# A change to a kernel

A Trainium2 kernel in raw Bass. Each change is traced through the code before it is run; then its result is given, and at the end why.

## The inputs

From the reference program:

~~~python
D_MODEL = 2048
BATCH = 1
SEQ = 256
DEPTH = 1
DEC_BATCH = 8
DEC_SEQ = 4
PAST_LEN = 2048
PAGE_SIZE = 128
N_BRANCH = 3
BRANCH_W = 3 * D_MODEL // 8
DK_A = 128
DV_A = 128
H_A = BRANCH_W // DV_A
CONV_W = 4
CHUNK_A = 64
DK_B = 64
DV_B = 128
H_B = BRANCH_W // DV_B
GLA_RANK = 16
GLA_NORMALIZER = 16.0
CHUNK_B = 16
N_C = 64
H_C = BRANCH_W // N_C
DECAY_LORA = 64
AAA_LORA = 64
GATE_LORA = 128
GN_EPS = 64e-5
D_FF = 5504
NORM_EPS = 1e-6
QKV_A = 2 * H_A * DK_A + H_A * DV_A
A_COLS = (QKV_A, H_A * DV_A, H_A, H_A)
B_COLS = (H_B * DK_B, H_B * DK_B, H_B * DV_B, H_B * DV_B, GLA_RANK)
C_COLS = (BRANCH_W, BRANCH_W, BRANCH_W, DECAY_LORA, AAA_LORA, GATE_LORA)
N_A = sum(A_COLS)
N_B = sum(B_COLS)
N_CC = sum(C_COLS)
N_GATE = N_BRANCH * D_MODEL
IN_COLS = (N_A, N_B, N_CC, N_GATE)
N_IN = sum(IN_COLS)
kernel_name = 'hybrid_gdn_gla_rwkv7_macaron_step'
~~~

The reference program's inputs, by name, type and shape:

~~~text
x_prompt: float32 [1, 256, 2048]
x_sample: float32 [8, 4, 2048]
state_gdn: float32 [1, 8, 6, 128, 128]
state_gdn_conv: float32 [1, 8, 3, 2304]
state_gla: float32 [1, 8, 6, 64, 128]
state_rwkv: float32 [1, 8, 12, 64, 64]
state_rwkv_shift: float32 [1, 8, 1, 2560]
w_in: float32 [1, 2048, 14108]
conv_a: float32 [1, 4, 2304]
a_log: float32 [1, 6]
dt_bias: float32 [1, 6]
gdn_norm: float32 [1, 128]
gla_gk_up: float32 [1, 16, 384]
gla_gk_bias: float32 [1, 384]
gla_norm: float32 [1, 128]
rwkv_mu: float32 [1, 2560]
rwkv_w0: float32 [1, 768]
rwkv_w_up: float32 [1, 64, 768]
rwkv_a0: float32 [1, 768]
rwkv_a_up: float32 [1, 64, 768]
rwkv_g_up: float32 [1, 128, 768]
rwkv_k_k: float32 [1, 768]
rwkv_k_a: float32 [1, 768]
rwkv_r_k: float32 [1, 768]
rwkv_ln_w: float32 [1, 768]
rwkv_ln_b: float32 [1, 768]
w_branch: float32 [1, 3, 768, 2048]
w_out: float32 [1, 2048, 2048]
norm_ff1: float32 [1, 2048]
w_ff1_up: float32 [1, 2048, 11008]
w_ff1_down: float32 [1, 5504, 2048]
norm_mix: float32 [1, 2048]
norm_ff2: float32 [1, 2048]
w_ff2_up: float32 [1, 2048, 11008]
w_ff2_down: float32 [1, 5504, 2048]
norm_final: float32 [2048]
~~~

## The kernel

This version passes the check below. Parts that the changes do not touch are left out, as marked.

~~~python
import math
from contextlib import ExitStack
import concourse.bass as bass
from concourse import mybir
F32 = mybir.dt.float32
F32R = mybir.dt.float32r
ALU = mybir.AluOpType
ACT = mybir.ActivationFunctionType
ADD, SUB, MUL = ALU.add, ALU.subtract, ALU.mult
P = 128
D = 2048
KD = D // P
TP, NSEQ, TS = 256, 8, 4
NT = TP + NSEQ * TS
FF = 5504
FT = FF // P
HALVES = (22, 21)
BW = 768
BT = BW // P
RANK, DLORA = 16, 64
N_A, N_B, N_C = 3084, 2320, 2560
COL_BA, COL_B, COL_LOW, COL_C = 3072, N_A, N_A + 2304, N_A + N_B
COL_GATE = N_A + N_B + N_C
EPS = 1e-6
GN_EPS = 64e-5
CP, CS = 32, TS
BLOCKS = ((0, 128, CP), (128, 128, CP), (256, 32, CS))
GAP = 3
SEQW = TP + GAP
PW = SEQW + NSEQ * (TS + GAP)
CW = (TP // CP) * (CP + 1) + NSEQ * (CS + 1)
RING = 4
SLOT = 1024
AHEAD = 2
R_FF1, R_MIX, R_FF2, R_FIN, R_MU, R_W0, R_A0, R_KK, R_KA, R_RK, R_LNW, R_LNB, R_GDN, R_GLA = (
    0, 16, 32, 48, 64, 84, 90, 96, 102, 108, 114, 120, 126, 127)
R_BIAS = 72
def plan():
    ph = []
    def add(name, per_body, times, groups):
        ph.append(dict(name=name, n=per_body, times=times, groups=groups))
    def ff(f):
        for h, tiles in enumerate(HALVES):
            add(f"up{f}{h}", 8, tiles // 2, 2)
            if tiles % 2:
                add(f"up{f}{h}t", 4, 1, 1)
            add(f"down{f}{h}", tiles, 2, 4)
# ... lines 48 to 57 left out
    use, group = [0] * RING, 2
# ... lines 59 to 62 left out
        use = [u + p["times"] * c for u, c in zip(use, p["per"])]
        group += p["times"] * p["groups"]
    return {p["name"]: p for p in ph}
PLAN = plan()
ORDER = list(PLAN)
WOVEN = ("inA", "inB", "inBt", "gate")
WOVEN_SLOTS = [(name, it, s) for name in WOVEN for it in range(PLAN[name]["times"])
               for s in range(PLAN[name]["n"])]
GROUPS_A = PLAN["inB"]["group0"] - PLAN["inA"]["group0"]
GROUPS_B = PLAN["gate"]["group0"] - PLAN["inB"]["group0"]
GROUPS_G = PLAN["branch"]["group0"] - PLAN["gate"]["group0"]
def build(nc, i, o):
    ctx = ExitStack()
    with ctx:
        base = (nc.sbuf_base + 63) // 64 * 64
        class Map:
            def __init__(self, at, end):
                self.at, self.end = (at + 31) // 32 * 32, end
            def __call__(self, name, shape, dt=F32):
                t = nc.alloc_sbuf_tensor_at(name, shape, dt, offset=self.at)
                n = 4
                for s in shape[1:]:
                    n *= s
                self.at += (n + 31) // 32 * 32
                assert self.at <= self.end, (name, self.at, self.end)
                return t
        fixed = Map(base, nc.sbuf_usable_end)
        x = fixed("x", [P, KD, NT])
        xh = fixed("xh", [P, KD, NT], F32R)
# ... lines 92 to 98 left out
        par1 = fixed("par1", [P, P])
        par2 = fixed("par2", [P, 75])
        low = fixed("low", [P, 2, NT])
# ... lines 102 to 116 left out
        hidh = hid("hidh", [P, HALVES[0], NT], F32R)
        hidl = hid("hidl", [P, HALVES[0], NT], F32R)
# ... lines 119 to 123 left out
        YB, YA, YC = 0, BT, 2 * BT
        BRANCHES, Y_OF = (0, 2, 1), (YA, YC, YB)
# ... lines 126 to 131 left out
        work = tmp("work", [P, 2, NT])
        prodt = tmp("prodt", [P, 2, NT])
        sq = tmp("sq", [P, 2, NT])
        rstd = tmp("rstd", [P, NT])
        normed = tmp("normed", [P, 2, NT])
# ... lines 137 to 139 left out
        projA = nc.dram_tensor("projA", (P, 24, PW), F32, kind="Internal").ap()
        projB = nc.dram_tensor("projB", (P, 18, NT), F32, kind="Internal").ap()
        gatesD = nc.dram_tensor("gatesD", (P, 3, KD * NT), F32, kind="Internal").ap()
        ps = ctx.enter_context(nc.psum_tensor("ps", [P, 8, 512], F32))
        sems = {}
        def sem(name):
            if name not in sems:
                sems[name] = ctx.enter_context(nc.semaphore(name))
            return sems[name]
# ... lines 149 to 151 left out
        multiplied = [sem(f"multiplied{q}") for q in range(RING)]
        acc_empty = sem("acc_empty")
        gate_ready = sem("gate_ready")
# ... lines 155 to 162 left out
        def source(name, s, it):
# ... lines 164 to 182 left out
            return w_branch[:, n, 3 * r:3 * r + 3, bass.ds((2 * it + pair) * 256, 256)], 3
        def use(p, s, it):
            q = s % RING
            return it * p["per"][q] + (p["base"][q] + s // RING)
        def ahead(p, s, it):
            s += AHEAD
            if s < p["n"]:
                return s % RING, use(p, s, it)
            s -= p["n"]
            return s, it * p["per"][s] + (p["base"][s] + p["per"][s])
        def turns(eng, p, body, unrolled=False):
            if p["times"] == 1 or unrolled:
                for it in range(p["times"]):
                    body(it)
            else:
                with eng.Fori(0, p["times"]) as it:
                    body(it)
        LAST = ORDER[-1]
        NORMED = ("up00", "low", "up10")
        WOVEN_REST = 4 * len(WOVEN_SLOTS)
        woven = {}
        def woven_units(engine, units):
            at = woven.get(engine, 0)
            woven[engine] = min(at + units, WOVEN_REST)
            return [divmod(u, 4) for u in range(at, woven[engine])]
        def sp_program(sp):
# ... lines 209 to 211 left out
            for name in ORDER:
                p = PLAN[name]
                def body(it):
                    for s in range(p["n"]):
                        q = s % RING
                        src, kk = source(name, s, it)
                        if kk > 1 and len(src.shape) == 4:
                            dst = raw[:, q, :].rearrange("p (k c n) -> p k c n", k=kk, c=2)
                            parts = [(dst[:, :, c, :], src[:, :, c, :]) for c in range(2)]
                        elif kk == 1:
                            f, h = int(name[4]), int(name[5])
                            parts = [(raw[:, q, c:c + 512],
                                      w_down[f][:, h * HALVES[0] + s, bass.ds(it * 1024 + c, 512)])
                                     for c in (0, 512)]
                        else:
                            dst = raw[:, q, 0:kk * 256].rearrange("p (k n) -> p k n", k=kk)
                            parts = [(dst[:, a:b, :], src[:, a:b, :]) for a, b in ((kk // 2, kk), (0, kk // 2))]
                        sp.wait_ge(lo_ready[q], use(p, s, it) + 1)
                        for dst, src in parts:
                            sp.dma_start(dst, src).then_inc(landed[q], 16)
                        if name == "branch" and s % 6 == 3:
                            pair = s // 6
                            sp.wait_ge(sem("B_whole"), 1)
                            sp.wait_ge(sem("kept_stored"), 16 * (GROUPS_A + GROUPS_B + GROUPS_G))
                            sp.wait_ge(acc_empty, it * 6 + (p["group0"] + 3 * pair - 3))
                            sp.dma_start(gates[:, pair, :, :],
                                         gatesD[:, :, bass.ds(it * (4 * NT) + 2 * pair * NT, 2 * NT)]).then_inc(sem("gates_landed"), 16)
# ... lines 239 to 246 left out
        def pe_program(pe):
            def three(out, q, col, rh, rl, start, stop):
                w, wl = hi[:, q, col:col + P], lo[:, q, col:col + P]
                pe.matmul(out, w, rh, start=start, stop=False)
                pe.matmul(out, w, rl, start=False, stop=False)
                return pe.matmul(out, wl, rh, start=False, stop=stop)
            def phase(name):
# ... lines 254 to 256 left out
                def body(it):
                    for s in range(p["n"]):
                        q = s % RING
                        pe.wait_ge(lo_ready[q], use(p, s, it) + 2)
                        if down:
                            for m in range(8):
                                g = it * 4 + (p["group0"] + m // 2)
                                if s == 0 and m % 2 == 0:
                                    pe.wait_ge(acc_empty, g - 3)
                                mm = three(ps[:, m, 0:NT], q, m * P, hidh[:, s, :], hidl[:, s, :],
                                           s == 0, s == p["n"] - 1)
                            mm.then_inc(multiplied[q], 1)
                            continue
                        size = 2 if br else 4
                        g, r = s // size, s % size
                        G = it * p["groups"] + (p["group0"] + g)
                        if r == 0:
                            pe.wait_ge(acc_empty, G - 1)
                        if s < 4 and name in NORMED:
                            pe.wait_ge(sem("xn_ready"), KD * NORMED.index(name) + 4 * (s + 1))
                        if name == "out" and s < 4:
                            pe.wait_ge(sem("merged_ready"), 2 * s + 2)
                        if br:
                            y0 = Y_OF[g % 3] + 3 * r
                            if s < 6:
                                pe.wait_ge(sem("y_ready"), 3 * (s + 1))
                            for k in range(3):
                                for c in range(2):
                                    mm = three(ps[:, g % 2 * 2 + c, 0:NT], q, (2 * k + c) * P,
                                               yh[:, y0 + k, :], yl[:, y0 + k, :],
                                               r == 0 and k == 0, r == 1 and k == 2)
                        else:
                            for k in range(4):
                                for c in range(2):
                                    mm = three(ps[:, g % 2 * 2 + c, 0:NT], q,
                                               (2 * k + c) * P, xh[:, 4 * r + k, :], xl[:, 4 * r + k, :],
                                               r == 0 and k == 0, r == 3 and k == 3)
                        mm.then_inc(multiplied[q], 1)
                turns(pe, p, body)
            def weave(units):
                for j, k in woven_units("pe", units):
                    name, it, s = WOVEN_SLOTS[j]
                    p, q, r = PLAN[name], s % RING, s % 4
                    if k == 0 and r == 0:
                        pe.wait_ge(acc_empty, p["group0"] + it * p["groups"] + s // 4)
                    if k == 0:
                        pe.wait_ge(lo_ready[q], use(p, s, it) + 2)
                    for c in range(2):
                        mm = three(ps[:, 6 + c, 0:NT], q, (2 * k + c) * P, xh[:, 4 * r + k, :],
                                   xl[:, 4 * r + k, :], r == 0 and k == 0, r == 3 and k == 3)
                    if k == 3:
                        mm.then_inc(multiplied[q], 1)
            pe_setup(pe)
            for name in ORDER:
                if name in NORMED:
                    pe_norm(pe, NORMED.index(name))
                if name in WOVEN:
                    continue
                if name.startswith("down"):
# ... lines 316 to 323 left out
            for kq in range(4):
                for b, (t0, n, _) in enumerate(BLOCKS):
                    r = 3 * kq + b
                    pe.wait_ge(sem("final_ready"), 4 * (kq + 1))
                    if r >= 4:
                        pe.wait_ge(sem("rows_out"), r - 3)
# ... lines 330 to 333 left out
        def hidden_before(name):
            f, h = int(name[4]), int(name[5])
            return f * FT + (HALVES[0] if h == 0 else FT)
        def pe_setup(pe):
            for q in range(RING):
                pe.nop().then_inc(multiplied[q], 1)
            pe.wait_ge(sem("consts"), 1)
            pe.wait_ge(sem("prow_landed"), PROWS * 16)
            pe.transpose(ps[:, 0, 0:P], prow[:, 0, :], ident[:, :])
            pe.transpose(ps[:, 1, 0:75], prow[0:75, 1, :], ident[0:75, 0:75]).then_inc(sem("par_turned"), 1)
            pe.wait_ge(sem("x_landed"), 48)
            for b, (t0, n, _) in enumerate(BLOCKS):
                for kq in range(4):
                    r = 4 * b + kq
                    if r >= 4:
                        pe.wait_ge(sem("x_copied"), r - 3)
                    for k in range(4):
                        mm = pe.transpose(ps[:, 2 + r % 4, k * P:k * P + n],
                                          xrow[0:n, b, (4 * kq + k) * P:(4 * kq + k + 1) * P],
                                          ident[0:n, 0:n])
                    mm.then_inc(sem("x_turned"), 1)
        def pe_norm(pe, n):
            for k in range(KD):
                pe.wait_ge(sem("sq_ready"), n * KD + k + 1)
                pe.matmul(ps[:, 7, 0:NT], ones[:, :], sq[:, k % 2, :], start=k == 0,
                          stop=k == KD - 1).then_inc(sem("sq_used"), 1)
        def act_program(act):
            def split(place):
                q, u = place
                act.wait_ge(landed[q], (u + 1) * 32)
                act.wait_ge(multiplied[q], u + 1)
                act.activation(hi[:, q, :], raw[:, q, :], ACT.Copy).then_inc(hi_ready[q], 1)
            def phase(name):
                p = PLAN[name]
                size = {"up": 4, "do": p["n"], "br": 2}.get(name[0:2], 4)
                def body(it):
                    for s in range(p["n"]):
                        q = s % RING
                        if not (name == LAST and it == 1 and s + AHEAD >= p["n"]):
                            split(ahead(p, s, it))
                        if (s + 1) % size:
                            continue
                        g = s // size
                        G = it * p["groups"] + (p["group0"] + g)
                        if name.startswith("up"):
                            act.wait_ge(multiplied[q], use(p, s, it) + 2)
                            act.activation(work[:, 0, :], ps[:, g % 2 * 2, 0:NT],
                                           ACT.Silu).then_inc(gate_ready, 1)
                            act.wait_ge(acc_empty, G + 1)
                            m = HALVES[int(name[3])] - 1 if name.endswith("t") else it * 2 + g
                            act.activation(hidh[:, bass.ds(m, 1), :], prodt[:, 0:1, :],
                                           ACT.Copy).then_inc(hid_hi, 1)
                        if name == "branch" and g % 3 == 0:
                            act.wait_ge(sem("gates_landed"), it * 32 + 16 * (g // 3 + 1))
                            gg = gates[:, g // 3, :, :]
                            act.activation(gg, gg, ACT.Sigmoid).then_inc(gate_ready, 1)
                        if name == "branch" and g % 3 == 2:
                            act.wait_ge(sem("gated"), it * 4 + 2 * (g // 3 + 1))
                            pair = bass.ds((it * 2 + g // 3) * 2, 2)
                            act.activation(xh[:, pair, :], merged[:, pair, :], ACT.Copy).then_inc(sem("merged_hi"), 1)
                turns(act, p, body, name == LAST)
            def weave(units):
                for j, k in woven_units("act", units):
                    name, it, s = WOVEN_SLOTS[j]
                    p, q = PLAN[name], s % RING
                    if k == 0:
                        split(ahead(p, s, it))
                    if k < 3 or s % 4 < 3:
                        continue
                    g = it * p["groups"] + s // 4
                    G = p["group0"] + g
                    n = G - PLAN["inA"]["group0"]
                    act.wait_ge(multiplied[q], use(p, s, it) + 2)
                    if n:
                        act.wait_ge(sem("kept_stored"), 16 * n)
                    else:
                        act.wait_ge(sem("consts"), 2)
                    if name == "inA":
                        act.activation(kept[:, :, GAP:SEQW], ps[:, 6:8, 0:TP], ACT.Copy)
                        act.activation(kept[:, :, SEQW:PW].rearrange("p c (b t) -> p c b t", t=GAP + TS)[:, :, :, GAP:],
                                       ps[:, 6:8, TP:NT].rearrange("p c (b t) -> p c b t", t=TS),
                                       ACT.Copy).then_inc(acc_empty, 1)
                        dst, src = projA[:, 2 * g:2 * g + 2, :], kept[:, :, :]
                    else:
                        act.activation(kept[:, :, 0:NT], ps[:, 6:8, 0:NT], ACT.Copy).then_inc(acc_empty, 1)
                        m = n - GROUPS_A
                        dst = (projB[:, 2 * m:2 * m + 2, :] if name != "gate" else
                               gatesD[:, g // 8, g % 8 * 2 * NT:(g % 8 * 2 + 2) * NT].rearrange("p (c t) -> p c t", c=2))
                        src = kept[:, :, 0:NT]
                    act.wait_ge(acc_empty, G + 1)
                    act.dma_start(dst, src).then_inc(sem("kept_stored"), 16)
            act_setup(act)
# ... lines 426 to 441 left out
        def act_split(act, src, dst, n, done):
            for k in range(n):
                act.activation(dst[:, k, :], src[:, k, :], ACT.Copy).then_inc(done, 1)
        def act_setup(act):
            pass
        def act_norm(act, n):
            groups = (2, PLAN["low"]["group0"], PLAN["up10"]["group0"],
                      PLAN[LAST]["group0"] + 8)[n]
            act.wait_ge(acc_empty, groups)
            if n == 0:
                act.wait_ge(sem("x_copied"), 12)
            for k in range(KD):
                if n or k > 1:
                    act.wait_ge(sem("sq_used"), n * KD + k - 1)
                act.activation(sq[:, k % 2, :], x[:, k, :], ACT.Square).then_inc(sem("sq_ready"), 1)
            act.wait_ge(sem("ms_ready"), n + 1)
            act.activation(rstd[:, :], rstd[:, :], ACT.Sqrt).then_inc(sem("root_ready"), 1)
            if n == 3:
                return
            for k in range(KD):
                act.wait_ge(sem("normed_ready"), n * KD + k + 1)
                act.activation(xh[:, k, :], normed[:, k % 2, :], ACT.Copy).then_inc(sem("xn_hi"), 1)
        def dve_program(dve):
            def split(place):
                q, u = place
                dve.wait_ge(hi_ready[q], u + 1)
                dve.tensor_tensor(lo[:, q, :], raw[:, q, :], hi[:, q, :].bitcast(F32),
                                  SUB).then_inc(lo_ready[q], 1)
            def phase(name):
                p = PLAN[name]
                size = {"up": 4, "do": p["n"], "br": 2}.get(name[0:2], 4)
                def body(it):
                    for s in range(p["n"]):
# ... lines 475 to 480 left out
                        G = it * p["groups"] + (p["group0"] + g)
                        if name.startswith("up"):
                            f, h = int(name[2]), int(name[3])
                            m = HALVES[h] - 1 if name.endswith("t") else it * 2 + g
                            F = f * FT + h * HALVES[0] + m
                            dve.wait_ge(multiplied[q], use(p, s, it) + 2)
                            dve.wait_ge(gate_ready, F + (KD // 2 * f + 1))
                            dve.tensor_tensor(prodt[:, 0, :], work[:, 0, :], ps[:, g % 2 * 2 + 1, 0:NT],
                                              MUL).then_inc(acc_empty, 1)
                            dve.wait_ge(hid_hi, F + 1)
                            dve.tensor_tensor(hidl[:, bass.ds(m, 1), :], prodt[:, 0:1, :],
                                              hidh[:, bass.ds(m, 1), :].bitcast(F32),
                                              SUB).then_inc(hid_lo, 1)
                        elif name.startswith("down"):
                            dve.wait_ge(multiplied[q], use(p, s, it) + 2)
                            for j in range(4):
                                xx = x[:, bass.ds(it * 8 + 2 * j, 2), :]
                                dve.scalar_tensor_tensor(xx, ps[:, 2 * j:2 * j + 2, 0:NT], 0.5, xx,
                                                         MUL, ADD).then_inc(acc_empty, 1)
                        elif name == "out":
                            dve.wait_ge(multiplied[q], use(p, s, it) + 2)
                            xx = x[:, bass.ds((it * 2 + g) * 2, 2), :]
                            dve.tensor_tensor(xx, ps[:, g % 2 * 2:g % 2 * 2 + 2, 0:NT], xx,
                                              ADD).then_inc(acc_empty, 1)
                        elif name == "low":
                            dve.wait_ge(multiplied[q], use(p, s, it) + 2)
                            dve.tensor_copy(low[:, :, :], ps[:, 0:2, 0:NT]).then_inc(acc_empty, 1)
                        elif name.startswith("in"):
                            m = (it * 2 + g) * 2
                            dve.wait_ge(multiplied[q], use(p, s, it) + 2)
                            b = g % 2 * 2
                            dve.tensor_copy(proj[:, bass.ds(m, 2), GAP:SEQW], ps[:, b:b + 2, 0:TP])
                            for c in range(2):
                                cp = dve.tensor_copy(
                                    proj[:, bass.ds(m + c, 1), SEQW:PW].rearrange(
                                        "p o (b t) -> p (o b) t", t=GAP + TS)[:, :, GAP:],
                                    ps[:, b + c, TP:NT].rearrange("p (b t) -> p b t", t=TS))
                            cp.then_inc(acc_empty, 1)
                        elif name == "branch":
                            n, m = g % 3, (it * 2 + g // 3) * 2
# ... lines 521 to 541 left out
            def weave(units):
                for j, k in woven_units("dve", units):
                    name, it, s = WOVEN_SLOTS[j]
                    if k == 3:
                        split(ahead(PLAN[name], s, it))
# ... lines 547 to 569 left out
        def dve_setup(dve):
            for q in range(RING):
                dve.nop().then_inc(lo_ready[q], 1)
            dve.wait_ge(sem("par_turned"), 1)
            dve.tensor_copy(par1[:, :], ps[:, 0, 0:P]).then_inc(acc_empty, 1)
            dve.tensor_copy(par2[:, :], ps[:, 1, 0:75]).then_inc(acc_empty, 1)
            for b, (t0, n, _) in enumerate(BLOCKS):
                for kq in range(4):
                    r = 4 * b + kq
                    dve.wait_ge(sem("x_turned"), r + 1)
                    dve.tensor_copy(x[:, 4 * kq:4 * kq + 4, t0:t0 + n],
                                    ps[:, 2 + r % 4, :].rearrange("p (k t) -> p k t", k=4)[:, :, 0:n]
                                    ).then_inc(sem("x_copied"), 1)
        def dve_norm(dve, n):
            dve.wait_ge(sem("sq_used"), KD * (n + 1))
            dve.tensor_scalar(rstd[:, :], ps[:, 7, 0:NT], 1.0 / D, EPS, MUL, ADD).then_inc(sem("ms_ready"), 1)
            dve.wait_ge(sem("root_ready"), n + 1)
            dve.reciprocal(rstd[:, :], rstd[:, :]).then_inc(sem("rstd_ready"), 1)
            dve.wait_ge(sem("rstd_ready"), n + 1)
            gain = (R_FF1, R_MIX, R_FF2, R_FIN)[n]
            for k in range(KD):
                if n == 3:
                    dve.scalar_tensor_tensor(x[:, k, :], x[:, k, :], par1[:, gain + k:gain + k + 1],
                                             rstd[:, :], MUL, MUL).then_inc(sem("final_ready"), 1)
                    continue
                if k > 1:
                    dve.wait_ge(sem("xn_ready"), n * KD + k - 1)
                dve.scalar_tensor_tensor(normed[:, k % 2, :], x[:, k, :], par1[:, gain + k:gain + k + 1],
                                         rstd[:, :], MUL, MUL).then_inc(sem("normed_ready"), 1)
                if k:
                    xn_low(dve, n, k - 1)
            if n < 3:
                xn_low(dve, n, KD - 1)
        def xn_low(dve, n, k):
            dve.wait_ge(sem("xn_hi"), n * KD + k + 1)
            dve.tensor_tensor(xl[:, k, :], normed[:, k % 2, :], xh[:, k, :].bitcast(F32),
                              SUB).then_inc(sem("xn_ready"), 1)
        class Steps:
            def __init__(self, eng, name):
                self.eng, self.name, self.n, self.done, self.needed = eng, name, 0, {}, {}
            def link(self, ins):
                self.n += 1
                ins.then_inc(sem(self.name), 1)
                self.eng.wait_ge(sem(self.name), self.n)
            def mark(self, ins, step):
                self.done[step] = self.done.get(step, 0) + 1
                ins.then_inc(sem(step), 1)
                if self.name != "pe_chain":
                    self.eng.wait_ge(sem(step), self.done[step])
            def need(self, step, by=1):
                self.needed[step] = self.needed.get(step, 0) + by
                self.eng.wait_ge(sem(step), self.needed[step])
        steps = {}
        def on(eng, name):
            if name not in steps:
                steps[name] = Steps(eng, name)
            return steps[name]
        y_c = y_at + YC * NT * 4
        y_a = y_at + YA * NT * 4
        proj = Map(arena0, y_c)("proj", [P, 24, PW])
        NEG = -math.exp(-0.5)
        def kind(b):
            t0, n, c = BLOCKS[b]
            return mk[b // 2], n, c, n // c, t0, (0, 4 * (CP + 1), 8 * (CP + 1))[b]
# ... lines 634 to 638 left out
        def recur_tiles(m, n, tag, ft, last):
            t = {}
            for k in ("m16", "off", "mt", "m2", "m2t", "tt"):
                t[k] = m(f"{k}{tag}", [P, 6, n])
            for k in last:
                t[k] = m(f"{k}{tag}", [P, 6, n])
            return t
        def maps_C(n, tag):
# ... lines 647 to 665 left out
            if n == P:
                t["s"] = m("sC", [P, 2, 3, P])
                t["so"] = f("soC", [P, 3, 64])
            else:
                t["sd"] = m("sdC", [P, NSEQ, P])
                t["s0"] = m("s0C", [P, NSEQ, P])
                t["um"] = m("umC", [32, NSEQ, P])
# ... lines 673 to 690 left out
        psf = ps[:, :, :].rearrange("p a b -> p (a b)")
        def region(r, n, m, rows=None):
            rows = slice(0, n) if rows is None else rows
            return psf[rows, r * 1024:(r + 1) * 1024].rearrange("p (h t) -> p h t", t=P)[:, 0:6, 0:m]
        def cell(r, q, n, m):
            return ps[0:n, 2 * r + q // 4, q % 4 * P:q % 4 * P + m]
        def parity(r, par, n, m):
            return ps[0:n, 2 * r + par, :].rearrange("p (h t) -> p h t", t=P)[:, 0:3, 0:m]
        def bc(ap, axis, size):
            ap = ap.unsqueeze(axis)
            shape = list(ap.shape)
            shape[axis] = size
            return ap.to_broadcast(shape)
        SOLVE = {P: (2, 3, 3, 3, 2, 2, 2), 32: (1, 1, 1)}
        def pe_solve(pe, t, n, weave):
            e = on(pe, "pe_chain")
            units = iter(SOLVE[n])
            I = ident[0:n, 0:n]
# ... lines 709 to 713 left out
            def square(a, at, second=True):
                for q in range(6):
                    mm = pe.matmul(cell(0, q, n, n), t[at][0:n, q, :], t[a][0:n, q, :], start=True, stop=True)
                if second:
                    for q in range(6):
                        mm = pe.matmul(cell(1, q, n, n), t[a][0:n, q, :], t[at][0:n, q, :], start=True, stop=True)
                return mm
            def extend(a):
                for q in range(6):
                    mm = pe.matmul(cell(2, q, n, n), t[a][0:n, q, :], t["tt"][0:n, q, :], start=True, stop=True)
                return mm
# ... lines 725 to 754 left out
        def dve_solve(dve, t, n, weave):
            e = on(dve, "dve_chain")
            units = iter(SOLVE[n])
            T = lambda k: t[k][0:n, :, :]
# ... lines 759 to 791 left out
        U = dict(start=8, feat=6, hist=16, shift=80, lora=4, kk=6, prod=8, tok=2, wz=2, z=1, scz=0, sco=2, s0t=1, ssz=1, sso=3,
# ... lines 793 to 816 left out
            def load_sd(p):
                for par in range(2):
                    pool.dma_start(ts["sd"][64 * par:64 * par + 64, :, 64 * par:64 * par + 64],
                                   i["state_rwkv"][0, :, 2 * p + par].rearrange("b v k -> v b k")).then_inc(sem("C_sd"), 16)
# ... lines 821 to 988 left out
        def chunks(ap, c):
            return ap.rearrange("p h (j t) -> p h j t", t=c)
        def cums(cs, p0, b, tiles=3):
            _, n, c, nch, _, c0 = kind(b)
            v = cs[:, p0:p0 + tiles, c0:c0 + nch * (c + 1)].rearrange("p h (j t) -> p h j t", t=c + 1)
            rep = lambda k: v[:, :, :, k:k + 1].to_broadcast([P, tiles, nch, c])
            return v[:, :, :, 1:], v[:, :, :, 0:c], rep(c // 2), rep(c), v[:, :, :, c]
# ... lines 996 to 1054 left out
        def act_norm_tail(e, act, tag, sq_):
            e.need("fin_eps")
            e.link(act.activation(sq_[:, :, :], sq_[:, :, :], ACT.Ln))
            e.mark(act.activation(sq_[:, :, :], sq_[:, :, :], ACT.Exp, scale=-0.5), "fin_rs")
        def dve_mixC(dve, weave):
# ... lines 1060 to 1069 left out
            for k in range(20):
# ... lines 1071 to 1073 left out
                W = PW - GAP
# ... lines 1075 to 1107 left out
            for b in range(3):
# ... lines 1109 to 1113 left out
                for g in range(2):
                    p0 = 3 * g
                    inc, exc, mid, end, _ = cums(csC, p0, b)
                    C = lambda k: chunks(t[k][:, :, :], c)
                    A = lambda k: t[k][:, :, :]
# ... lines 1119 to 1160 left out
                    if n == P:
                        for j in range(nch):
                            u = slice(CP * j, CP * j + CP)
                            e.need("sc_z")
                            e.mark(dve.tensor_tensor(t["z"][u, :, :], ps[u, 0, 0:3 * P].rearrange("p (h t) -> p h t", t=P),
                                                     t["zb"][u, :, :], ADD), "sc_z_kept")
                            weave(U["scz"])
                            e.need("sc_os")
                            for par in range(2):
                                h = slice(64 * par, 64 * par + 64)
                                s = t["s"][h, g, :, h]
                                e.link(dve.tensor_tensor(s, s, t["pl"][h, :, j:j + 1].to_broadcast([64, 3, 64]), MUL))
                                ins = dve.tensor_tensor(s, ps[h, 4, 0:3 * P].rearrange("p (h t) -> p h t", t=P)[:, :, h], s, ADD)
                                if par:
                                    e.mark(ins, "sc_s_kept")
                                else:
# ... lines 1177 to 1224 left out
            Y = ybuf[:, YC:YC + 6, :]
# ... lines 1226 to 1256 left out
        def maps_A(n, tag):
# ... lines 1258 to 1271 left out
            t["pl"] = m("pl" + tag, [P, 6, 8])
            if n == P:
                t["s"] = m("sA", [P, 6, P])
            else:
                for k in range(2):
                    t["s0", k] = m(f"s0A{k}", [P, NSEQ, P])
                t["um"] = m("umA", [32, NSEQ, P])
# ... lines 1279 to 1308 left out
            def load(h):
                pool.dma_start(t["s0", h % 2][:, :, :], src(h)).then_inc(sem(f"{tag}_s0_{h % 2}"), 16)
# ... lines 1311 to 1411 left out
        def pe_head_norm(e, pe, tag, sq_):
            e.need("hn_sq")
            for h in range(6):
                mm = pe.matmul(ps[:, h, 0:NT], ones[:, :], sq_[:, h, :], start=True, stop=True)
            e.mark(mm, "hn_sum")
# ... lines 1417 to 1468 left out
        def dve_mixA(dve, weave):
# ... lines 1470 to 1484 left out
            W = PW - GAP
# ... lines 1486 to 1514 left out
            for b in range(3):
# ... lines 1516 to 1520 left out
                R = lambda k: t[k][0:n, :]
                T = lambda k: t[k][0:n, :, 0:n]
# ... lines 1523 to 1565 left out
                if n == P:
                    for j in range(nch):
                        u = slice(CP * j, CP * j + CP)
                        e.need("sc_z")
                        e.mark(dve.tensor_tensor(t["z"][u, :, :], region(0, n, P, u), t["zb"][u, :, :], ADD), "sc_z_kept")
                        weave(U["ascz"])
                        e.need("sc_os")
                        s = t["s"][:, :, :]
                        e.link(dve.tensor_tensor(s, s, t["pl"][:, :, j:j + 1].to_broadcast([P, 6, P]), MUL))
                        e.mark(dve.tensor_tensor(s, region(1, P, P), s, ADD), "sc_s_kept")
                        weave(U["asco"])
                else:
                    for h in range(6):
# ... lines 1579 to 1586 left out
                        e.link(dve.tensor_tensor(s0, s0, bc(t["pl"][:, h, :], 2, P), MUL))
# ... lines 1588 to 1597 left out
        def dve_head_norm(e, dve, tag, sq_, gate, y0, gain, meanwhile=None):
            Y = ybuf[:, y0:y0 + 6, :]
            e.mark(dve.tensor_tensor(sq_[:, :, :], Y, Y, MUL), "hn_sq")
            e.need("hn_sum")
            e.mark(dve.tensor_scalar(sq_[:, :, :], ps[:, 0:6, 0:NT], 1.0 / P, EPS, MUL, ADD), "fin_eps")
            if meanwhile:
                meanwhile(0, 2 * BT)
            e.need("fin_rs")
            e.link(dve.scalar_tensor_tensor(Y, Y, par1[:, gain:gain + 1], sq_[:, :, :], MUL, MUL))
            e.link(dve.tensor_tensor(Y, Y, gate, MUL))
# ... lines 1608 to 1616 left out
        def maps_B(n, tag):
# ... lines 1618 to 1623 left out
            t["pl"] = m("pl" + tag, [P, 3, 8])
            if n == P:
                t["s"] = m("sB", [P, 3, P])
            else:
                for k in range(2):
                    t["s0", k] = m(f"s0B{k}", [P, NSEQ, P])
                t["vm"] = m("vmB", [32, 2, NSEQ, P])
# ... lines 1631 to 1752 left out
        Y_ORDER = [y + k for y in Y_OF for k in range(BT)]
        def split_y(act, tiles):
            for k in tiles:
                act.activation(yh[:, k, :], ybuf[:, k, :], ACT.Copy).then_inc(sem("y_hi"), 1)
        def dve_mixB(dve, weave):
# ... lines 1758 to 1773 left out
            for b in range(3):
# ... lines 1775 to 1782 left out
                C = lambda k: chunks(t[k][:, :, :], c)
                A = lambda k: t[k][:, :, :]
# ... lines 1785 to 1800 left out
                e.need("B_tok_kept")
                if n == P:
                    for j in range(nch):
                        e.need("sc_os")
                        s = t["s"][:, :, :]
                        e.link(dve.tensor_tensor(s, s, t["pl"][:, :, j:j + 1].to_broadcast([P, 3, P]), MUL))
                        e.mark(dve.tensor_tensor(s, ps[:, 3, 0:3 * P].rearrange("p (h t) -> p h t", t=P), s, ADD), "sc_s_kept")
                        weave(U["bsco"])
                else:
                    for p in range(3):
# ... lines 1811 to 1819 left out
                        e.link(dve.tensor_tensor(s0, s0, bc(t["pl"][:, p, :], 2, P), MUL))
# ... lines 1821 to 1832 left out
            def rest(k0, k1):
                for k in range(k0, k1):
                    y = Y_ORDER[k]
                    dve.wait_ge(sem("y_hi"), k + 1)
                    dve.tensor_tensor(yl[:, y, :], ybuf[:, y, :], yh[:, y, :].bitcast(F32), SUB).then_inc(sem("y_ready"), 1)
# ... lines 1838 to 1847 left out
        PROWS = len(vectors) + 2
        def pool_program(pool):
            made = [0]
            def chain(ins):
                made[0] += 1
                ins.then_inc(sem("pool_chain"), 1)
                pool.wait_ge(sem("pool_chain"), made[0])
            def keep(t, conds, fill=0.0):
                for cond, b0, pattern, mult in conds:
                    chain(pool.affine_select(out=t, in_=t, compare_op=cond, fill=fill, base=b0,
                                             pattern=pattern, channel_multiplier=mult))
            GE = ALU.is_ge
# ... lines 1860 to 1896 left out
        def _(sp):
            sp_program(sp)
        @block.gpsimd
        def _(pool):
            pool_program(pool)
        @block.scalar
        def _(act):
            act_program(act)
        @block.vector
        def _(dve):
            dve_program(dve)
        @block.tensor
        def _(pe):
            pe_program(pe)
INS = ["x_prompt", "x_sample", "state_gdn", "state_gdn_conv", "state_gla", "state_rwkv", "state_rwkv_shift",
# ... lines 1912 to 1915 left out
OUTS = [("y_prompt", (1, TP, D)), ("y_sample", (NSEQ, TS, D)),
# ... lines 1917 to 1921 left out
def kernel(**inputs):
# ... lines 1923 to 1926 left out
    arrays, ins, outs = {}, {}, {}
    for name in INS:
        a = np.ascontiguousarray(inputs[name])
        arrays[f"in_{name}"] = a
        ins[name] = nc.dram_tensor(f"in_{name}", a.shape, mybir.dt.from_np(a.dtype), kind="ExternalInput").ap()
    for name, shape in OUTS:
        outs[name] = nc.dram_tensor(f"out_{name}", shape, F32, kind="ExternalOutput").ap()
# ... lines 1934 to 1937 left out
~~~

## The check

Each version is built for the chip and then run in the instruction-level simulator with its race detector on. The run must end, and the outputs must be finite and agree with the reference within bounds. A version can fail by a data race, a semaphore race, a deadlock, NaN or inf, wrong values, a read of memory that it has not written, or a refusal by the build. The simulator fills memory that was never written with NaN and refuses most reads of bytes that still belong to an earlier tile. The race detector takes semaphore waits and drains, with what follows from them, as order. Queue order serves between TensorE's matmuls and transposes, except in the row-tile case below; on another engine it does not order a compute instruction's write after an earlier compute instruction's read, whatever the distance. It also counts as data races, when nothing orders them, two engines on one PSUM bank and 32-partition quadrant, reads included; two matmuls from different row tiles of one tiling mode into one bank and quadrant; and two Pool instructions in which different Q7 cores both read or both write the same 16 partitions, the cores being counted from each operand's start partition. A wait on an engine's compute instruction covers its earlier compute instructions. Most reads of SBUF or PSUM bytes last written under another tensor's name are refused, padding included.

## Change 1, to the kernel above

~~~diff
--- before.py
+++ after.py
@@ -195,10 +195,17 @@
                 for it in range(p["times"]):
                     body(it)
             else:
-                with eng.Fori(0, p["times"]) as it:
+                first = 0
+                if p["name"] in LATE_NORM:
+                    body(0)
+                    first = 1
+                with eng.Fori(first, p["times"]) as it:
                     body(it)
         LAST = ORDER[-1]
         NORMED = ("up00", "low", "up10")
+        LATE_NORM = ("up00", "up10")
+        def late(name, it, s):
+            return name in LATE_NORM and isinstance(it, int) and it == 0 and s == 3
         WOVEN_REST = 4 * len(WOVEN_SLOTS)
         woven = {}
         def woven_units(engine, units):
@@ -292,6 +299,8 @@
                                                (2 * k + c) * P, xh[:, 4 * r + k, :], xl[:, 4 * r + k, :],
                                                r == 0 and k == 0, r == 3 and k == 3)
                         mm.then_inc(multiplied[q], 1)
+                        if late(name, it, s):
+                            pe_norm(pe, NORMED.index(name))
                 turns(pe, p, body)
             def weave(units):
                 for j, k in woven_units("pe", units):
@@ -308,8 +317,8 @@
                         mm.then_inc(multiplied[q], 1)
             pe_setup(pe)
             for name in ORDER:
-                if name in NORMED:
-                    pe_norm(pe, NORMED.index(name))
+                if name == "low":
+                    pe_norm(pe, 1)
                 if name in WOVEN:
                     continue
                 if name.startswith("down"):
@@ -376,12 +385,15 @@
                         g = s // size
                         G = it * p["groups"] + (p["group0"] + g)
                         if name.startswith("up"):
-                            act.wait_ge(multiplied[q], use(p, s, it) + 2)
-                            act.activation(work[:, 0, :], ps[:, g % 2 * 2, 0:NT],
-                                           ACT.Silu).then_inc(gate_ready, 1)
-                            act.wait_ge(acc_empty, G + 1)
+                            if late(name, it, s):
+                                act_root(act, NORMED.index(name))
+                            f, h = int(name[2]), int(name[3])
+                            F = f * FT + h * HALVES[0] + (HALVES[h] - 1 if name.endswith("t") else it * 2 + g)
+                            act.wait_ge(sem("gate_scaled"), F + 1)
+                            act.activation(work[:, 1, :], work[:, 0, :], ACT.Silu).then_inc(gate_ready, 1)
+                            act.wait_ge(sem("prod_ready"), F + 1)
                             m = HALVES[int(name[3])] - 1 if name.endswith("t") else it * 2 + g
-                            act.activation(hidh[:, bass.ds(m, 1), :], prodt[:, 0:1, :],
+                            act.activation(hidh[:, bass.ds(m, 1), :], prodt[:, 1:2, :],
                                            ACT.Copy).then_inc(hid_hi, 1)
                         if name == "branch" and g % 3 == 0:
                             act.wait_ge(sem("gates_landed"), it * 32 + 16 * (g // 3 + 1))
@@ -450,17 +462,31 @@
             act.wait_ge(acc_empty, groups)
             if n == 0:
                 act.wait_ge(sem("x_copied"), 12)
+            def high(k):
+                act.wait_ge(sem("normed_ready"), n * KD + k + 1)
+                act.activation(xh[:, k, :], normed[:, k % 2, :], ACT.Copy).then_inc(sem("xn_hi"), 1)
+            if n in (0, 2):
+                for k in range(KD):
+                    high(k)
+                for k in range(2):
+                    act_square(act, n, k)
+                return
             for k in range(KD):
-                if n or k > 1:
-                    act.wait_ge(sem("sq_used"), n * KD + k - 1)
-                act.activation(sq[:, k % 2, :], x[:, k, :], ACT.Square).then_inc(sem("sq_ready"), 1)
+                act_square(act, n, k)
+            act_root(act, n)
+            if n == 1:
+                for k in range(KD):
+                    high(k)
+        def act_square(act, n, k):
+            if n or k > 1:
+                act.wait_ge(sem("sq_used"), n * KD + k - 1)
+            act.activation(sq[:, k % 2, :], x[:, k, :], ACT.Square).then_inc(sem("sq_ready"), 1)
+        def act_root(act, n):
+            if n in (0, 2):
+                for k in range(2, KD):
+                    act_square(act, n, k)
             act.wait_ge(sem("ms_ready"), n + 1)
             act.activation(rstd[:, :], rstd[:, :], ACT.Sqrt).then_inc(sem("root_ready"), 1)
-            if n == 3:
-                return
-            for k in range(KD):
-                act.wait_ge(sem("normed_ready"), n * KD + k + 1)
-                act.activation(xh[:, k, :], normed[:, k % 2, :], ACT.Copy).then_inc(sem("xn_hi"), 1)
         def dve_program(dve):
             def split(place):
                 q, u = place
@@ -483,12 +509,19 @@
                             f, h = int(name[2]), int(name[3])
                             m = HALVES[h] - 1 if name.endswith("t") else it * 2 + g
                             F = f * FT + h * HALVES[0] + m
+                            if late(name, it, s):
+                                dve_root(dve, NORMED.index(name))
                             dve.wait_ge(multiplied[q], use(p, s, it) + 2)
+                            dve.tensor_tensor(work[:, 0, :], ps[:, g % 2 * 2, 0:NT], rstd[:, :],
+                                              MUL).then_inc(sem("gate_scaled"), 1)
+                            dve.tensor_tensor(prodt[:, 0, :], ps[:, g % 2 * 2 + 1, 0:NT], rstd[:, :],
+                                              MUL).then_inc(acc_empty, 1)
+                            dve.wait_ge(acc_empty, G + 1)
                             dve.wait_ge(gate_ready, F + (KD // 2 * f + 1))
-                            dve.tensor_tensor(prodt[:, 0, :], work[:, 0, :], ps[:, g % 2 * 2 + 1, 0:NT],
-                                              MUL).then_inc(acc_empty, 1)
+                            dve.tensor_tensor(prodt[:, 1, :], work[:, 1, :], prodt[:, 0, :],
+                                              MUL).then_inc(sem("prod_ready"), 1)
                             dve.wait_ge(hid_hi, F + 1)
-                            dve.tensor_tensor(hidl[:, bass.ds(m, 1), :], prodt[:, 0:1, :],
+                            dve.tensor_tensor(hidl[:, bass.ds(m, 1), :], prodt[:, 1:2, :],
                                               hidh[:, bass.ds(m, 1), :].bitcast(F32),
                                               SUB).then_inc(hid_lo, 1)
                         elif name.startswith("down"):
@@ -581,25 +614,33 @@
                                     ps[:, 2 + r % 4, :].rearrange("p (k t) -> p k t", k=4)[:, :, 0:n]
                                     ).then_inc(sem("x_copied"), 1)
         def dve_norm(dve, n):
+            if n in (1, 3):
+                dve_root(dve, n)
+            gain = (R_FF1, R_MIX, R_FF2, R_FIN)[n]
+            for k in range(KD):
+                gk = par1[:, gain + k:gain + k + 1]
+                if n == 3:
+                    dve.scalar_tensor_tensor(x[:, k, :], x[:, k, :], gk,
+                                             rstd[:, :], MUL, MUL).then_inc(sem("final_ready"), 1)
+                    continue
+                if k > 1:
+                    dve.wait_ge(sem("xn_ready"), n * KD + k - 1)
+                if n == 1:
+                    dve.scalar_tensor_tensor(normed[:, k % 2, :], x[:, k, :], gk,
+                                             rstd[:, :], MUL, MUL).then_inc(sem("normed_ready"), 1)
+                else:
+                    dve.tensor_scalar(normed[:, k % 2, :], x[:, k, :], gk, None,
+                                      MUL).then_inc(sem("normed_ready"), 1)
+                if k:
+                    xn_low(dve, n, k - 1)
+            if n < 3:
+                xn_low(dve, n, KD - 1)
+        def dve_root(dve, n):
             dve.wait_ge(sem("sq_used"), KD * (n + 1))
             dve.tensor_scalar(rstd[:, :], ps[:, 7, 0:NT], 1.0 / D, EPS, MUL, ADD).then_inc(sem("ms_ready"), 1)
             dve.wait_ge(sem("root_ready"), n + 1)
             dve.reciprocal(rstd[:, :], rstd[:, :]).then_inc(sem("rstd_ready"), 1)
             dve.wait_ge(sem("rstd_ready"), n + 1)
-            gain = (R_FF1, R_MIX, R_FF2, R_FIN)[n]
-            for k in range(KD):
-                if n == 3:
-                    dve.scalar_tensor_tensor(x[:, k, :], x[:, k, :], par1[:, gain + k:gain + k + 1],
-                                             rstd[:, :], MUL, MUL).then_inc(sem("final_ready"), 1)
-                    continue
-                if k > 1:
-                    dve.wait_ge(sem("xn_ready"), n * KD + k - 1)
-                dve.scalar_tensor_tensor(normed[:, k % 2, :], x[:, k, :], par1[:, gain + k:gain + k + 1],
-                                         rstd[:, :], MUL, MUL).then_inc(sem("normed_ready"), 1)
-                if k:
-                    xn_low(dve, n, k - 1)
-            if n < 3:
-                xn_low(dve, n, KD - 1)
         def xn_low(dve, n, k):
             dve.wait_ge(sem("xn_hi"), n * KD + k + 1)
             dve.tensor_tensor(xl[:, k, :], normed[:, k % 2, :], xh[:, k, :].bitcast(F32),
~~~

### Trace

1. Hunks in order.
 - `turns`: for `LATE_NORM` phases `body(0)` runs with an integer, then `Fori(1, times)`. `late` is true only at it=0, s=3 of up00 and up10.
 - PE: `pe_norm` (bank 7, `sq_ready`, `sq_used`) moves to after slot 3 of those phases; only "low" keeps it before the phase.
 - ACT up: waits on new `gate_scaled`, Silu goes `work[:,0]` to `work[:,1]`, then waits on new `prod_ready` and copies `prodt[:,1:2]`.
 - `act_norm`: n=0,2 makes xh first, then two squares. The other 14 squares and the root move to `act_root`.
 - DVE up: `dve_root`, then two PSUM reads scaled by `rstd`, then the product in `prodt[:,1]`.
 - `dve_norm`: for n=0,2 it scales x by the gain only, without `dve_root` in front.

2. Does the split loop count correctly? up00 has 22//2 = 11 turns: integer 0, then 1..10. `use(p,s,it)` is `it*per + const` in both forms. G for it=0 is 2 and 3; at it=5 it is 12 and 13; at it=10 it is 22 and 23. The count is unchanged. up01 and up01t are outside `LATE_NORM` and stay as before. `source`, lines 164 to 182, is left out in part; integer turns already occur for up01t.

3. Can the moved norm deadlock? ACT in `act_norm(0)` does 16 `high(k)` fed by DVE's `normed_ready`; DVE's k waits `xn_ready` k-1, fed by its own `xn_low` after `xn_hi`. Then come squares 0 and 1. PE slots 0..3 need `xn_ready` 4, 8, 12, 16 and lo parts. ACT's split at s=1 supplies slot 3; at s=2 it waits for PE slot 0, at s=3 for PE slot 1. PE then enters `pe_norm`: k=0 needs `sq_ready` 1. ACT square k=2 waits `sq_used` 1, k=15 waits 14. `sq_used` 16 releases DVE's `tensor_scalar`, `ms_ready` releases Sqrt, `root_ready` releases the reciprocal. DVE's body head, lines 475 to 480, is left out, but the slots it can need are split by ACT before `act_root`. No printed wait closes a cycle. For n=2, square 0 waits 31 and square 1 waits 32, both reached by norm 1.

4. Bank 7 and its neighbours. Up uses banks 0..3, so `pe_norm` in bank 7 shares no bank with up's groups. The next bank 7 write, m=7 of down00, follows `pe.wait_ge(acc_empty, g - 3)`, and those increments come from DVE instructions after the bank 7 read. A wait on a compute instruction covers its engine's earlier compute instructions, so this closes. At n=2, `act.wait_ge(acc_empty, groups)` precedes squares, therefore the woven readers of bank 7 are finished.

5. PSUM groups. Both reads of banks g%2*2 and +1 are on DVE; the second carries `acc_empty`, still once per group. PE's wait G-1 therefore covers both reads two groups back. ACT no longer reads these banks.

6. `work` and `prodt`, both `[P, 2, NT]`, so index 1 exists. For F=0: `gate_scaled` 1, Silu, `gate_ready` 1, product, `prod_ready` 1, `hid_hi` 1, hidl. DVE reads its own `prodt[:,0]` after `dve.wait_ge(acc_empty, G + 1)`. With F=1, could `prodt[:,1]` be overwritten while hidl of F=0 still reads it? The F=1 `gate_scaled` increment is later than hidl on DVE; ACT waits for it, and DVE waits for ACT's `gate_ready` 2. That chain covers hidl. `work[:,0]` is rewritten after `hid_hi` 1, which covers Silu. In f=1, F=43 asks `gate_ready` 43+8+1 = 52: 43 earlier Silus, 8 sigmoids, and this one. The count agrees.

7. Lifetime of `rstd`. It comes from x before down00, as xh does, and remains until norm 1, so up01 uses the matching value. Algebraically, a per-token factor commutes with the matmul; it is applied before Silu and to the other half. Writes at the next root come after waits that cover the last scaled product.

8. What did the removed head of `dve_norm(0)` order? Formerly it began `dve.wait_ge(sem("sq_used"), KD * (n + 1))`. Those matmuls followed ACT squares, which followed `act.wait_ge(sem("x_copied"), 12)`. Every DVE copy into x was thereby complete before DVE read x. The new n=0 path starts with
 `dve.tensor_scalar(normed[:, k % 2, :], x[:, k, :], gk, None, MUL)`
 and only `if k > 1` waits.

9. Follow the setup by number. DVE copies r=0..11; r=8 (b=2, kq=0) writes `x[:, 0:4, 256:288]`. DVE's last printed wait is `x_turned` 12. PE issued r=11 after `x_copied` 8, so that wait proves copies r=0..7 complete, and with them the earlier `par1` copy. It does not prove r=8..11. k=0 then reads `x[:, 0, 0:288]`, including columns 256..287 from r=8. k=1 also has no wait before its read; the first wait is inside `xn_low(dve, 0, 0)`, on `xn_hi` 1. ACT's `x_copied` wait orders ACT, and reaches DVE only through that `xn_hi`, after both reads.

10. Could the queue close it? Three copies stand between r=8 and the k=0 read. The Trainium skill's Vector engine page says the DRAIN does not make a same-engine read-after-write safe, and that a semaphore or one intervening DVE op removed the stale read in its measurement. On silicon the distance may thus save the value. The check's detector, however, takes semaphores and drains as order, and queue order between TensorE's matmuls and transposes, the row-tile case apart. Its wording on distance names a write after a read, so some doubt remains for this direction. The call site in lines 547 to 569 is left out; the old code needed no extra wait there.

11. Does n=2 share it? `out` writes x tiles 0,1 in its first group. Later PE groups wait `acc_empty`, and DVE waits for their `multiplied`, so that write is covered. For tiles 14,15 DVE has already waited `xn_hi`, which follows ACT's `acc_empty` wait. This closes, so the suspect pair is in norm 0 alone. From k=2 there too, `xn_hi` carries `x_copied` 12.

12. New operands: `gk` is a `[P,1]` SBUF fp32 scalar, and `rstd` with one PSUM input is legal on VectorE. Weighing up: counts, banks and values hold. The one open item is the unordered DVE write r=8 against DVE reads k=0 and k=1, met early and independent of data. The forecast is a data race on x, tempered by the unseen call site and by the three intervening copies.

Verdict before the run: it fails with a data race (chance of passing: 37 in 100).

### Result

The version failed with a data race.

~~~text
RaceCondition: Single-core race (core 0)
READ(x_49) without proper synchronization with prior op WRITE(x_49) which is DVE instruction #11, but this READ is only synchronized with DVE instructions through #10.
Prior Instruction I-5722 : DVE TensorCopy wait:S[x_turned]>=9 out=[dt.float32@x_49_set+256:[[4608, 128], [288, 4], [1, 32]]] in=[dt.float32@ps_set+1024:[[4096, 128], [128, 4], [1, 32]]]  update:S[x_copied]++1
Current Instruction I-5733 : DVE TensorScalarPtr out=[dt.float32@normed_87_set:[[576, 128], [1, 288]]] in=[dt.float32@x_49_set:[[4608, 128], [1, 288]], dt.float32@par1_58_set:[[128, 128], [1, 1]]] op0=AluOpType.mult reverse0=False op1=AluOpType.bypass reverse1=False apply_transpose=False is_tensor_scalar_addr=False is_scalar_tensor_tensor=False is_tensor_tensor_scan=False negate_second_output=False  update:S[normed_ready]++1
~~~

## Trying a fix

Steps 8 and 9 found this. `x_turned`>=9 marks copy r=8, DVE instruction #11, writing `x` at +256. The `TensorScalarPtr` into `normed` is k=0, covered only through #10. A DVE wait for `x_copied` 12 before k=0 covers k=1 too.

~~~diff
--- before.py
+++ after.py
@@ -617,4 +617,6 @@
             if n in (1, 3):
                 dve_root(dve, n)
+            if n == 0:
+                dve.wait_ge(sem("x_copied"), 12)
             gain = (R_FF1, R_MIX, R_FF2, R_FIN)[n]
             for k in range(KD):
~~~

The twelve setup copies each raise `x_copied` once, and ACT already waits for 12, so the new wait is reachable and orders every write of `x` before k=0 and k=1. DVE issued those copies itself, so no cycle arises. Norm 2 is covered by the waits of `out`. The remaining risk is a second fault hidden behind this early one, in the moved root, the reused `work` and `prodt` halves, or left-out lines. Chance of passing: 84 in 100.

The patched version passed the check.

The pass confirms that the wait for `x_copied` 12 closes the race in norm 0, k=1 included, and that nothing it hid fails the check; the patched version was not run on a chip. It cures the fault. "Norm 2 is covered by the waits of `out`" holds for the early tiles; the last ones rest on `xn_hi`, which follows ACT's `acc_empty` wait.

## Why change 1 failed

The deciding rule comes from the check and the message: DVE queue order does not order this read after that write, so a completion wait has to. Before the change, `dve_norm` began with a wait on `sq_used`. PE's matmuls behind it followed ACT's squares, and these followed ACT's own wait on the copies.

On a chip harm is unlikely (not run). Three DVE copies lie between r=8 and k=0, and the Trainium skill's Vector engine page reports that one intervening DVE op removed the stale read. That is a measurement, not a guarantee.

The trace in hindsight. Steps 8 and 9 decided the case and hold. The result settles step 10's doubt over the direction of the hazard: the detector rejects a DVE read after a DVE write across three intervening copies. The call site of `dve_norm`, left out, evidently supplied no wait that covers r=8. Steps 2, 3 and 10 leaned in part on left-out lines. The finding needed only those of step 10, the call site, and the message fills that gap: it shows the read covered only through #10. The pass of the patched version agrees with step 12's view that the other counts, banks and values hold.

To carry over. When a block that holds waits is moved behind a read that relied on them, on any engine but TensorE, trace which earlier writes of the same engine those waits ordered, also through other engines, and count how far the remaining waits reach before the first read.
